# A change to a kernel

A Trainium2 kernel in raw Bass. Each change is traced through the code before it is run; then its result is given, and at the end why.

## The inputs

From the reference program:

~~~python
D_MODEL = 1024
BATCH = 1
SEQ = 256
DEPTH = 1
HEAD_DIM = 64
RWKV_HEADS = 8
RWKV_WIDTH = RWKV_HEADS * HEAD_DIM
MOBA_HEADS = 8
MOBA_WIDTH = MOBA_HEADS * HEAD_DIM
DECAY_LORA = 64
AAA_LORA = 64
GATE_LORA = 160
MOBA_BLOCK = 256
MOBA_TOPK = 3
Q_CHUNK = 64
ROT_DIM = HEAD_DIM // 4
ROPE_THETA = 500000.0
D_FF = 2816
CONV_WIDTH = 3
NORM_EPS = 1e-6
GN_EPS = 64e-5
N_BRANCH = 2
RWKV_IN = 3 * RWKV_WIDTH + DECAY_LORA + AAA_LORA + GATE_LORA
MOBA_IN = 3 * MOBA_WIDTH
GATE_IN = N_BRANCH * D_MODEL
IN_COLS = RWKV_IN + MOBA_IN + GATE_IN
DEPTH_2 = 2
CHUNK = 64
Q_BLOCK = 128
N_MIXERS = 2
N_HEADS = 16
D_ATT = N_HEADS * HEAD_DIM
SSM_GROUP = 16
D_SSM = D_MODEL
N_GROUPS = D_SSM // SSM_GROUP
STATE = 64
_FF_RAW = -(-8 * D_MODEL // 3)
D_FF_2 = -(-_FF_RAW // 256) * 256
N_FOX = (DEPTH_2 + 1) // 2
N_S5 = DEPTH_2 // 2
EPS = 1e-6
DT_MIN = 1e-3
DT_MAX = 1e-1
_drawn_inputs = setup_inputs
def setup_inputs(seed=0):
    out = dict(first_inputs(seed))
    for name, value in second_inputs(seed + 1).items():
        if name != "x":
            out[name + "_2"] = value
    return out
def setup_inputs(seed=0):
    import zlib
    import numpy as np
    out = dict(_drawn_inputs(seed))
    spreads = {}
    factors = {'w_decay_up': 5.408,
     'rwkv_ln_g': 5.681,
     'rwkv_ln_b': 4.033,
     'q_norm_g': 8.0,
     'k_norm_g': 8.0,
     'ffn_conv_b': 3.472,
     'fox_q_gain_2': 4.602,
     'fox_k_gain_2': 4.59,
     's5_lam_re_2': 8.0,
     's5_c_re_2': 2.684,
     's5_c_im_2': 2.681,
     'mix_post_gain_2': 2.981,
     'ffn_pre_gain_2': 2.71,
     'ffn_post_gain_2': 3.9}
    for name, (base, spread) in spreads.items():
        noise = np.random.default_rng([zlib.crc32(name.encode()), seed]).standard_normal(out[name].shape)
        drawn = base * np.exp(spread * noise) if base else spread * noise
        out[name] = jnp.asarray(drawn.astype(out[name].dtype))
    for name, factor in factors.items():
        out[name] = (out[name] * factor).astype(out[name].dtype)
    return out
~~~

## The kernel

This version passes the check below. Parts that the changes do not touch are left out, as marked.

~~~python
from contextlib import ExitStack
import numpy as np
import concourse.bass as bass
from concourse import mybir
ALU = mybir.AluOpType
ACT = mybir.ActivationFunctionType
F32 = mybir.dt.float32
F32R = mybir.dt.float32r
BF16 = mybir.dt.bfloat16
I32 = mybir.dt.int32
AX = mybir.AxisListType.X
P = 128
# ... lines 13 to 68 left out
    def done(self, sem, *event, by=1):
        n = self.counts[id(sem)] = self.counts.get(id(sem), 0) + by
        assert self.values.get(event, (sem, n)) == (sem, n), event
        self.values[event] = (sem, n)
        return sem
    def also(self, event, same_as):
        self.values[event] = self.values[same_as]
    def at(self, *event):
        return self.values[event]
# ... lines 78 to 81 left out
        self.done, self.also = marks.done, marks.also
    def at(self, *event):
        return None, 0
# ... lines 85 to 89 left out
    def wait_ge(self, sem, value):
        if self.seen.get(id(sem), 0) < value:
            self.eng.wait_ge(sem, value)
            self.seen[id(sem)] = value
# ... lines 94 to 113 left out
def order_of_work():
    order = []
    def emit(*piece):
        order.append(piece)
    wps = [Bank(("w", i)) for i in range(4)]
    tps = [Bank(("t", i)) for i in range(4)]
    at = {"load": 0, "split": 0, "use": 0, "piece": 0}
    wpair = [0]
    pending, soon, background, fillers = [], [], [], []
# ... lines 123 to 125 left out
    def bank():
        for _ in range(4):
            b = tps.pop(0)
            tps.append(b)
# ... lines 130 to 145 left out
    def stream(name, nk, acts, after=None, banks=None):
# ... lines 147 to 156 left out
        def beside():
            for g in list(background):
                if next(g, g) is g:
                    background.remove(g)
# ... lines 161 to 202 left out
    def settle():
        while background:
            whole(background.pop(0))
# ... lines 206 to 244 left out
            start_root(ready)
        norm["tok"] = None
        return lambda: do(0), second
    def flat(ready):
        return tuple(e for part in ready for e in part) if isinstance(ready, list) else (ready,)
    def start_root(ready):
        busy = norm["h"]
        r = norm["r"] = norm["r"] + 1
        norm["tok"] = None
        def root():
            for j in range(2):
                emit("square_sum", r, j, flat(ready[j]) + busy)
                yield
            emit("root", r)
            norm["tok"] = r
        background.insert(0, root())
    def take(dst, name, j, c0, w, func, b, extra=()):
        assert norm["tok"] is not None
        emit("take", dst, name, j, c0, w, func, b.name, norm["tok"], extra)
        b.free = (("take", name, j),)
    emit("eps")
    emit("first_loads")
    for c in range(2):
        emit("x_load", c)
        load_next()
    for _ in range(NR - 4):
        load_next()
    emit("tables")
    for _ in range(2):
        load_next()
    x0 = [[(("x_in", c, j),) for c in range(2)] for j in range(2)]
    for kbs in ([0], [1], [2, 3]):
        to_acts("x", x0, main, 8, gain=("norm1_g", 0), kbs=kbs)
        if kbs[0] < 2:
            split_next()
    start_root(x0)
    emit("moba_loads")
    def rope_tables():
        for i in range(3):
            emit("rope_table", i)
            yield
        emit("rope_table", 3)
    def take_heads(kind, i, c, name, dst, banks):
        for j in range(2):
            take(dst, name, j, 512 * c, 512, "Copy", banks[j])
            emit("head_squares", kind, i, c, j, name)
    def heads_T(src, dst, nt_, ready, gain=None, extra=(), kbs=None):
        toks = []
        for kb in kbs or range(nt_ // 2):
            b, p = bank(), new()
            emit("heads_T", p, src, dst, kb, gain, b.name, b.free, [kb_of(ready[j], kb) for j in range(2)], extra)
            b.free = (("heads_T", p),)
            toks.append(("heads_T", p))
        return tuple(toks)
    def attention(kind, nh, qk_t, v_t, step, toks=None):
        ob = None
        toks = [] if toks is None else toks
        for h_ in range(nh + 4):
            if h_ < nh and h_ % 2 == 0:
                bs = [bank(), bank()]
                emit("scores", kind, h_ // 2, [b.name for b in bs], [b.free for b in bs], qk_t)
                for u in range(2):
                    emit("scored", kind, h_ + u, bs[u].name)
                    bs[u].free = (("exp", kind, h_ + u),)
            g = h_ - 4
            if g >= 0:
                if g % 4 == 0:
                    ob = bank()
                    ob.held = True
                    obfree = ob.free
                emit("values", kind, g, ob.name, obfree, v_t)
                if g % 4 == 3:
                    emit("heads_out", kind, g // 4, ob.name)
                    ob.free = (("heads_out", kind, g // 4),)
                    ob.held = False
                    toks.append(("heads_out", kind, g // 4))
            step()
            if 2 <= h_ <= nh + 1:
                g, b = h_ - 2, bank()
                emit("probs_T", kind, g, b.name, b.free)
# ... lines 325 to 344 stand in the diff
    settle()
    emit("shift_zero")
    z_parts, zb_free, zt_free = {}, [(), ()], [()]
    def evacuate(name, banks, w):
        for j in range(2):
            take("zt", name, j, 0, w, "Copy", banks[j], zt_free[0])
    def take_z(name, dst, w, mu0):
        tiles = [(i, min(P, w - i * P)) for i in range((w + P - 1) // P)]
        done = ()
        for kb in range(0, len(tiles), 2):
            n, rows = len(tiles[kb:kb + 2]), tiles[kb:kb + 2][-1][1]
            b, ib = bank(), (kb // 2) % 2
            emit("z_shift", name, dst, kb, n, rows, mu0, ib, b.name, b.free, zb_free[ib])
            b.free = (("z_copy", name, kb),)
            zb_free[ib] = tuple(("z", name, kb, sub) for sub in range(n))
            done += zb_free[ib]
            zt_free[0] = (("z_copy", name, kb),)
            yield
        z_parts[name] = done
    emit("lora_loads")
    def decay_prep():
        emit("lora_acts", z_parts["wl"])
        for kb in range(2):
            bs = [bank(), bank(), bank()]
            emit("lora_up", kb, [b.name for b in bs], [b.free for b in bs], z_parts["wl"])
            for i, b in enumerate(bs):
                b.free = ((("decay", "aaa", "gate")[i], 2 * kb + 1),)
        yield
        emit("decay_scan", z_parts["wl"])
        yield
        emit("decay_exp")
        yield
    def key_prep():
        emit("key_squares", z_parts["wk"])
        yield
        b = bank()
        emit("key_root", b.name, b.free)
        b.free = (("key_sqrt",),)
        yield
        for kb in range(2):
            b = bank()
            emit("key_spread", kb, b.name, b.free)
            b.free = (("kk", kb),)
        yield
        emit("key_mix")
        yield
    def bonus_prep():
        emit("bonus_rk", z_parts["wr"])
        for c in range(2):
            b = bank()
            emit("v_tokens", c, b.name, b.free, z_parts["wv"])
            b.free = (("v_tokens", c),)
        yield
        for kb in range(2):
            b = bank()
            emit("bonus_sum", kb, b.name, b.free, z_parts["wv"])
            b.free = (("bonus", kb),)
        yield
    def rwkv_inputs():
        jobs = []
        def work():
            while jobs and next(jobs[0], jobs) is jobs:
                jobs.pop(0)
        last_z = []
        for name, dst, w, m0, then in (("wl", "lor", 288, 12, decay_prep), ("wk", "zk", 512, 4, key_prep),
                                       ("wr", "zr", 512, 0, None), ("wv", "zv", 512, 8, bonus_prep)):
            g = stream(name, 8, main)
            for _ in range(4):
                next(g)
                work()
                yield "slab"
            banks = whole(g)
            while last_z and last_z[0] not in z_parts:
                work()
                yield "work"
            last_z[:] = [name]
            evacuate(name, banks, w)
            jobs.append(take_z(name, dst, w, m0))
            if then is not None:
                jobs.append(then())
# ... lines 425 to 428 left out
    fillers.append(projections)
    fill(2)
    qk_t = heads_T("mq", "mqT", 4, [("rotate", 0, j) for j in range(2)])
    fill(2)
    qk_t += heads_T("mk", "mkT", 4, [("rotate", 1, j) for j in range(2)])
# ... lines 434 to 445 left out
    fillers.append(gate_slabs)
# ... lines 447 to 510 left out
    fillers.append(branch_b())
# ... lines 512 to 536 left out
    def residual(stage, names, nk, acts, first, between=None):
# ... lines 538 to 543 left out
        if between is not None:
            pending.append(between)
# ... lines 546 to 587 left out
    for i in range(5):
# ... lines 589 to 593 left out
        background.append(conv_tiles(i, 2, "at0", f"ua{i}", 0, "at1", f"ub{i}", 0))
# ... lines 595 to 597 left out
    background.append(conv_tiles(5, 1, "at0", "ut", 0, "at0", "ut", 256))
# ... lines 599 to 608 left out
        done = [[(("post", i, c, j),) for c in range(2)] for j in range(2)]
# ... lines 610 to 620 left out
                emit("post_bias", i, j)
        def half_way(banks):
            take_in(1, 0, banks)
            close(0)
        banks = whole(begun or stream(names[0], nk, acts))
        emit("root_table", i)
        for j in range(2):
            take_in(0, j, banks)
        first, second = turnover(done, *then) if then is not None else (lambda: None, None)
        banks = whole(stream(names[1], nk, acts, {(0, 0): beside_tail, (0, 1): biases, (0, TAIL - 1): half_way, (1, 2): lambda b_: first()}))
        take_in(1, 1, banks)
        close(1)
        gain_free[0] = tuple(("post_times", i, c, j) for c in range(2) for j in range(2))
        norm["h"] = tuple(("post", i, c, j) for c in range(2) for j in range(2))
        return done, second
    def swiglu(l, second, then=None, **more):
        ffn = Acts(f"f{l + 1}")
        sg_free = [(), ()]
        def groups(i, ready):
            to_acts(f"sg{i % 2}", ready, ffn, 4, k0=4 * i)
            sg_free[i % 2] = (ffn.tok[4 * i + 3],)
        for i in range(5):
            name, dst = f"{l}ug{i}", f"sg{i % 2}"
            banks = whole(stream(name, 8, main, {(0, 2): lambda b_: second()} if i == 0 else None))
            for j in range(2):
                take(dst, name, j, 0, 512, "Silu", banks[j], sg_free[i % 2])
            up = f"{l}uu{i}"
            banks = whole(stream(up, 8, main))
            for j in range(2):
                emit("gate_up", dst, name, up, j, 0, 512, banks[j].name)
                banks[j].free = (("gate_up", up, j),)
            pending.append(lambda i=i, up=up: groups(i, [("gate_up", up, j) for j in range(2)]))
        name = f"{l}ut"
        banks = whole(stream(name, 8, main))
        for j in range(2):
            take("sg1", name, j, 0, 256, "Silu", banks[j], sg_free[1])
            emit("gate_up", "sg1", name, name, j, 256, 256, banks[j].name)
            banks[j].free = (("gate_up", name, j),)
        to_acts("sg1", [("gate_up", name, j) for j in range(2)], ffn, 2, k0=20)
        return postnorm([f"{l}dn0", f"{l}dn1"], 22, ffn, then, **more)
    emit("fox_start", x2_all)
    told = {}
    def forget_gates():
        for _ in range(4):
            yield
        emit("forget_split")
        yield
        b = bank()
        b.held = True
        emit("forget_mm", b.name, b.free, tuple(e for k in range(8) for e in both_sides(main.tok[k])))
        while norm["tok"] is None:
            yield
        emit("forget_row", b.name, norm["tok"])
        yield
        emit("forget_take", b.name)
        b.free, b.held = (("forget_take",),), False
        yield
        emit("forget", 0, None)
        yield
        emit("forget", 1, None)
        yield
        emit("forget", 2, None)
        yield
        emit("forget", 3, None)
        yield
        emit("forget", 4, None)
        for n_ in range(3):
            emit("forget_part", n_)
            yield
            if n_ < 2:
                emit("forget_rest", n_)
    background.append(forget_gates())
    for i, name in enumerate(("fq", "fk")):
        for c in range(2):
            banks = whole(stream(f"{name}{c}", 8, main, {(0, 0): lambda b_, f=second: f()} if name == "fq" and c == 0 else None))
            take_heads("f", i, c, f"{name}{c}", name, banks)
    settle()
    b = bank()
    emit("forget_q", b.name, b.free)
    b.free = (("forget_q",),)
# ... lines 701 to 707 stand in the diff
        for j in range(2):
            emit("head_norm", "f", 1, j)
            for kb in (2 * j, 2 * j + 1):
                qk_t.extend(heads_T("fq", "fqT", 8, [("head_norm", "f", 0, j) for j in range(2)], gain="fgq", extra=(("fgq",),), kbs=[kb]))
            yield
        for kb in range(4):
            qk_t.extend(heads_T("fk", "fkT", 8, [("head_norm", "f", 1, j) for j in range(2)], gain="fox_g", kbs=[kb]))
            if kb % 2:
                yield
    background.append(fox_norms())
    for c in range(2):
        banks = whole(stream(f"fv{c}", 8, main))
        for j in range(2):
            take("fv", f"fv{c}", j, 512 * c, 512, "Copy", banks[j])
    settle()
    def fox_gates():
        for c in range(2):
            banks = yield from stream(f"fg{c}", 8, main)
            for j in range(2):
                take("fgt", f"fg{c}", j, 512 * c, 512, "Sigmoid", banks[j])
            yield
    q_o = []
    way_out = stream("fo0", 8, main)
    def gated_heads(kb):
        emit("gated_heads", kb, q_o[kb])
    def gated_ready(kb):
        return [("gated_heads", kb, j) for j in range(2)]
    def fox_out():
        gated_heads(0)
        gated_heads(1)
        yield
        to_acts("fq", gated_ready(0), main, 8, kbs=[0])
        yield
        to_acts("fq", gated_ready(1), main, 8, kbs=[1])
        gated_heads(2)
        yield
        next(way_out)
        yield
        to_acts("fq", gated_ready(2), main, 8, kbs=[2])
        yield
        next(way_out)
        yield
    fillers.append(fox_gates())
    fillers.append(fox_out())
    half = [0]
    def step4():
        half[0] += 1
        if half[0] % 3 == 0 or half[0] > 30:
            fill()
    fox_ready = tuple(qk_t) + (("forget_q",), ("forget_part", 2), ("chead",))
    attention("f", 16, fox_ready, tuple(("take", f"fv{c}", j) for c in range(2) for j in range(2)), step4, q_o)
    gated_heads(3)
    finish()
    next(way_out)
    to_acts("fq", gated_ready(3), main, 8, kbs=[3])
    x3, second = postnorm(["fo0", "fo1"], 8, main, ("ffn_pre", 0), way_out)
    x3_all = tuple(e for j in range(2) for c in range(2) for e in x3[j][c])
    emit("s5_loads", x3_all)
    def s5_tables():
        for i in range(5):
            emit("s5_columns", i, x3_all)
            yield
        yield
        yield
        emit("c_compact")
        yield
        for k in range(3):
            for i in range(3):
                emit("c_power", k, i)
                yield
        for i in range(4):
            b = bank()
            emit("a_rows", i, b.name, b.free)
            b.free = (("a_rows", i),)
            yield
        emit("s5_skip")
        for k in (2, 1, 0):
            for i in range(6):
                emit("b_power", k, i)
                yield
# ... lines 788 to 809 left out
    background.append(s5_tables())
# ... lines 811 to 834 left out
    background.append(last_spread())
    background.append(local_weights())
# ... lines 837 to 839 left out
    soon.append(lambda: u_t[0].extend(heads_T("h", "uT", 8, us_ready, kbs=[0, 1])))
# ... lines 841 to 921 left out
    sg.append(stream("sg1", 8, main, banks=b2))
# ... lines 923 to 943 left out
    soon.append(lambda: (gated(2), gated(3)))
# ... lines 945 to 952 left out
def place(nc, ctx):
# ... lines 954 to 967 left out
    t.st = sb("st", [P, 64])
    t.nt = sb("nt", [P, 4, 64])
    t.bank = {}
    for kind in "wt":
# ... lines 972 to 974 left out
    with ExitStack() as s1:
# ... lines 976 to 989 left out
        t.qkg = sb("qkg", [P, 4, 64], F32, s1)
        t.posi = sb("posi", [P, 2], I32, s1)
        t.rope = sb("rope", [P, 6, 2, 8], F32, s1)
        t.mrs = sb("mrs", [P, 32], F32, s1)
        t.mss = t.st[:, 8:40].rearrange("p (i j h) -> p i j h", i=2, j=2)
        t.mrr = t.mrs[:, :].rearrange("p (i j h) -> p i j h", i=2, j=2)
# ... lines 996 to 1030 left out
        t.at = [sb(f"at{i}", [P, 2, 512], F32, s3) for i in range(2)]
# ... lines 1032 to 1106 left out
def sync_program(eng, nc, t, s, m, A, out, order):
# ... lines 1108 to 1137 left out
    def moba_loads():
        fetch(t.qkg[:, :, :], A["qkg"], s.att, "gains")
# ... lines 1140 to 1166 left out
def scalar_program(eng, nc, t, s, m, order):
# ... lines 1168 to 1203 left out
    def square_sum(r, j, waits):
        wait_all(waits)
        activate(t.h[:, j, :], t.x[:, j, :], ACT.Square, accum_out=t.st[:, j:j + 1]).then_inc(m.done(s.act_out, "square_sum", r, j), 1)
    @part
    def take(dst, name, j, c0, w, func, b, r, extra):
# ... lines 1209 to 1212 left out
        activate(t.dst[dst][:, j, c0:c0 + w], t.bank[b][:, 0:w], f, scale=t.st[:, 2 + j:3 + j]).then_inc(m.done(s.act_out, "take", name, j), 1)
# ... lines 1214 to 1221 left out
    def head_squares(kind, i, c, j, name):
        scratch, src = (t.sq, (t.mq, t.mk)[i]) if kind == "m" else (t.sqj[:, :], (t.fq, t.fk)[i])
        act.wait_ge(*m.at("take", name, j))
        if j:
            act.wait_ge(*m.at("head_sums", kind, i, c, 0))
        elif c:
            act.wait_ge(*m.at("head_sums", kind, i, 0, 1))
        elif i:
            act.wait_ge(*m.at("head_sums", kind, 0, 1 if kind == "f" else 0, 1))
# ... lines 1231 to 1366 left out
    def post_square(i, name, c, j, b):
# ... lines 1368 to 1370 left out
        activate(t.sqj[:, :], t.bank[b][:, :], ACT.Square, accum_out=t.st[:, 40 + 2 * j + c:41 + 2 * j + c]).then_inc(
# ... lines 1372 to 1374 left out
    def root_table(i):
        act.wait_ge(*m.at("eps", 3))
        activate(t.st[:, 54:55], t.eps[:, 0:1], ACT.Sqrt, bias=t.eps[:, 0:1], scale=1.0).then_inc(m.done(s.act_out, "root_table", i), 1)
    @part
    def post_root(i, j):
        act.wait_ge(*m.at("post_square", i, 1, j))
        act.wait_ge(*m.at("post_bias", i, j))
        activate(t.st[:, 48 + j:49 + j], t.st[:, 41 + 2 * j:42 + 2 * j], ACT.Sqrt, bias=t.st[:, 50 + j:51 + j], scale=1.0 / D).then_inc(
# ... lines 1383 to 1472 left out
        act.wait_ge(*m.at("s5_y", kb))
        activate(y2.rearrange("p k (j s) -> p k j s", s=4), t.bank[b][:, :].rearrange("p (k s j) -> p k j s", k=2, s=4), ACT.Gelu_apprx_tanh).then_inc(
            m.done(s.act_out, "s5_gelu", kb), 1)
        act.wait_ge(*m.at("s5_gelu", kb))
        activate(t.acts["a"][0][:, 2 * kb:2 * kb + 2, :], y2, ACT.Copy).then_inc(m.done(s.act_out, "s5_hi", kb), 1)
    @part
    def glu_gate(c, j, b):
        act.wait_ge(*m.at("grp", f"sg{c}", j))
        activate(t.h[:, j, c * 512:(c + 1) * 512], t.bank[b][:, :], ACT.Sigmoid).then_inc(m.done(s.act_out, "glu_gate", c, j), 1)
    @part
    def glu(kb, b, freed):
        act.wait_ge(*m.at("glu_y", kb))
        activate(t.acts["a"][0][:, 2 * kb:2 * kb + 2, :], t.uT[:, 2 * kb:2 * kb + 2, :], ACT.Copy).then_inc(m.done(s.act_out, "glu_hi", kb), 1)
    for name, *args in order:
        if name in do:
            do[name](*args)
def vector_program(eng, nc, t, s, m, order):
    V = nc.vector
    dve = Waiter(eng)
    do = {}
    two_pi = float(2 * np.pi)
    def part(f):
        do[f.__name__] = f
        return f
    def wait_all(events):
        for e in events:
            dve.wait_ge(*m.at(*e))
    def after_last():
        dve.wait_ge(*m.last(s.dve_out))
    def rsqrt(dst, src, n, scale, add, *event):
        mm_, xh, tt = t.nt[:, 0, 0:n], t.nt[:, 1, 0:n], t.nt[:, 2, 0:n]
        y = t.nt[:, 3, 0:n]
        V.tensor_scalar(mm_, src, scale, add, ALU.mult, ALU.add).then_inc(m.done(s.dve_out, "rsqrt_m", *event), 1)
        V.tensor_scalar(xh, src, scale * 0.5, add * 0.5, ALU.mult, ALU.add).then_inc(m.done(s.dve_out, "rsqrt_half", *event), 1)
        dve.wait_ge(*m.at("rsqrt_m", *event))
        V.tensor_scalar(tt.bitcast(I32), mm_.bitcast(I32), 1, None, ALU.logical_shift_right).then_inc(m.done(s.dve_out, "rsqrt_bits", *event), 1)
        dve.wait_ge(*m.at("rsqrt_bits", *event))
        V.tensor_scalar(y.bitcast(I32), tt.bitcast(I32), -1.0, float(RSQ), ALU.mult, ALU.add).then_inc(m.done(s.dve_out, "rsqrt_y", *event), 1)
        for i in range(3):
            after_last()
            V.tensor_tensor(tt, y, y, ALU.mult).then_inc(m.done(s.dve_out, "rsqrt_square", i, *event), 1)
            after_last()
            V.tensor_tensor(tt, tt, xh, ALU.mult).then_inc(m.done(s.dve_out, "rsqrt_xy", i, *event), 1)
            after_last()
            V.scalar_tensor_tensor(dst if i == 2 else y, tt, 1.5, y, ALU.subtract, ALU.mult).then_inc(
                m.done(s.dve_out, *(event if i == 2 else ("rsqrt_step", i, *event))), 1)
    @part
    def split(n):
        w = 2 * SLABS[n][2]
        dve.wait_ge(*m.at("hi", n))
        V.tensor_tensor(t.wlo[n % NR][:, 0:w], t.raw[n % NR][:, 0:w], t.whi[n % NH][:, 0:w].bitcast(F32),
                        ALU.subtract).then_inc(m.done(s.dve_lo, "lo", n), 1)
    @part
    def to_acts(p, src, kb, acts, k, gain, b, freed, ready, extra):
        hi, lo = t.acts[acts]
        if gain is None:
            dve.wait_ge(*m.at("hi_of", p, 1))
            V.tensor_tensor(lo[:, k:k + 2, :], by2(t.bank[b][:, :]), hi[:, k:k + 2, :].bitcast(F32), ALU.subtract).then_inc(
                m.done(s.dve_out, "lo_of", p, 1), 1)
            return
        for sub in range(2):
            dve.wait_ge(*m.at("hi_of", p, 1))
            V.scalar_tensor_tensor(lo[:, k + sub, :], t.bank[b][:, sub * S:(sub + 1) * S], vcol(t, gain[0], gain[1] + sub),
                                   hi[:, k + sub, :].bitcast(F32), ALU.mult, ALU.subtract).then_inc(m.done(s.dve_out, "lo_of", p, sub), 1)
    @part
    def turn_side(p, j, kb, gname, g0, b, freed, ready):
        hi, lo = t.acts["a"]
        for sub in range(2):
            k, cols = 2 * kb + sub, slice(j * P, (j + 1) * P)
            dve.wait_ge(*m.at("hi_of", p, 1))
            V.scalar_tensor_tensor(lo[:, k, cols], t.bank[b][:, sub * P:(sub + 1) * P], vcol(t, gname, g0 + k),
                                   hi[:, k, cols].bitcast(F32), ALU.mult, ALU.subtract).then_inc(m.done(s.dve_out, "lo_of", p, sub), 1)
    @part
    def root(r):
        for j in range(2):
            dve.wait_ge(*m.at("square_sum", r, j))
        rsqrt(t.st[:, 2:4], t.st[:, 0:2], 2, 1.0 / D, 1e-6, "root", r)
    @part
    def rope_table(i):
        posf, ang, trn = t.rope[:, 0, :, 0], t.rope[:, 1, :, :], t.rope[:, 2, :, :]
        tmp8 = t.rope[:, 5, :, :]
        if i == 0:
            dve.wait_ge(*m.at("moba_in"))
            V.tensor_copy(posf, t.posi[:, :]).then_inc(m.done(s.dve_out, "positions"), 1)
            dve.wait_ge(*m.at("tab"))
            after_last()
            for j in range(2):
                V.tensor_scalar(ang[:, j, :], const(t, "invf", 8), posf[:, j:j + 1], None, ALU.mult).then_inc(m.done(s.dve_out, "angles", j), 1)
            after_last()
            V.tensor_scalar(trn, ang, 1 / two_pi, MAGIC, ALU.mult, ALU.add).then_inc(m.done(s.dve_out, "turns"), 1)
        elif i == 1:
            dve.wait_ge(*m.at("turns"))
            V.tensor_scalar(trn, trn, MAGIC, None, ALU.subtract).then_inc(m.done(s.dve_out, "whole_turns"), 1)
            after_last()
            V.scalar_tensor_tensor(ang, trn, -6.28125, ang, ALU.mult, ALU.add).then_inc(m.done(s.dve_out, "reduced_1"), 1)
            after_last()
            V.scalar_tensor_tensor(ang, trn, -(two_pi - 6.28125), ang, ALU.mult, ALU.add).then_inc(m.done(s.dve_out, "reduced"), 1)
        elif i == 2:
            dve.wait_ge(*m.at("reduced"))
            V.tensor_scalar(ang, ang, 3.1415925, -3.1415925, ALU.min, ALU.max).then_inc(m.done(s.dve_out, "rope_angle"), 1)
            after_last()
            V.scalar_tensor_tensor(tmp8, ang, -1.0, ang, ALU.mult, ALU.max).then_inc(m.done(s.dve_out, "rope_abs"), 1)
            after_last()
            V.tensor_scalar(tmp8, tmp8, -1.0, float(np.pi / 2), ALU.mult, ALU.add).then_inc(m.done(s.dve_out, "rope_shifted"), 1)
        else:
            dve.wait_ge(*m.at("moba_in"))
            V.tensor_scalar(t.qkg[:, 0:3:2, :], t.qkg[:, 0:3:2, :], 0.125, None, ALU.mult).then_inc(m.done(s.dve_out, "q_gain"), 1)
    @part
    def head_squares(kind, i, c, j, name):
        scratch, ss = (t.sq, t.mss[:, i, j, :]) if kind == "m" else (t.sqj[:, :], t.fs4[:, i, j, 8 * c:8 * c + 8])
# ... lines 1583 to 1592 stand in the diff
    def head_norm(kind, i, j):
        n = 8 if kind == "m" else 16
# ... lines 1595 to 1601 stand in the diff
        V.tensor_tensor(d, d, wide(r, 64), ALU.mult).then_inc(m.done(s.dve_out, "head_unit", i, j), 1)
        dve.wait_ge(*m.at("q_gain"))
        after_last()
        V.tensor_tensor(d, d, t.qkg[:, i, :].unsqueeze(1).to_broadcast([P, n, 64]), ALU.mult).then_inc(
            m.done(s.dve_out, "head_norm", kind, i, j), 1)
    def softmax_tiles(kind):
        return (t.mmx, t.mnb, t.msum, t.mprob, t.mprobT) if kind == "m" else (t.fmx, t.fnb, t.frs, t.fprob, t.fprobT)
    @part
    def scored(kind, h_, b):
        mx, nb, _, _, _ = softmax_tiles(kind)
        mx, nb = mx[:, h_ % 4, :], nb[:, h_ % 4, :]
        dve.wait_ge(*m.at("scores", kind, h_))
        V.tensor_reduce(mx[:, 0:1], t.bank[b][:, 0:P], AX, ALU.max).then_inc(m.done(s.dve_out, "max_0", kind, h_), 1)
        V.tensor_reduce(mx[:, 1:2], t.bank[b][:, P:3 * P], AX, ALU.max).then_inc(m.done(s.dve_out, "max_1", kind, h_), 1)
        after_last()
        if kind == "f":
            V.tensor_tensor(mx, mx, t.cqt[:, :, h_], ALU.add).then_inc(m.done(s.dve_out, "max_c", h_), 1)
            after_last()
        if h_ >= 4:
            dve.wait_ge(*m.at("probs_T", kind, h_ - 4))
        if kind == "f":
            V.scalar_tensor_tensor(nb, mx, -1.0, t.cqt[:, :, h_], ALU.mult, ALU.add).then_inc(m.done(s.dve_out, "neg_max", kind, h_), 1)
        else:
            V.tensor_scalar(nb, mx, -1.0, None, ALU.mult).then_inc(m.done(s.dve_out, "neg_max", kind, h_), 1)
    @part
    def probs_T(kind, g, b, freed):
        dve.wait_ge(*m.at("probs_T", kind, g))
        if g >= 2:
            dve.wait_ge(*m.at("values", kind, g - 2))
        V.tensor_copy(softmax_tiles(kind)[4][g % 2], t.bank[b][:, 0:3 * P]).then_inc(m.done(s.dve_out, "probT", kind, g), 1)
    @part
    def heads_out(kind, q, ob):
        g = 4 * q + 3
        r4 = softmax_tiles(kind)[2][:, :, g - 3:g + 1]
        dst = t.yb if kind == "m" else t.fq
        dve.wait_ge(*m.at("exp", kind, g))
        V.reciprocal(r4, r4).then_inc(m.done(s.dve_out, "sums_inv", kind, q), 1)
        o4 = t.bank[ob][:, :].rearrange("p (j h d) -> p j h d", j=2, h=4)
        d4 = dst[:, :, (g - 3) * 64:(g + 1) * 64].rearrange("p j (h d) -> p j h d", h=4)
        dve.wait_ge(*m.at("values", kind, g))
        after_last()
        V.tensor_tensor(d4[:, 0], o4[:, 0], wide(r4[:, 0, :], 64), ALU.mult).then_inc(m.done(s.dve_out, "heads_out_0", kind, q), 1)
        V.tensor_tensor(d4[:, 1], o4[:, 1], wide(r4[:, 1, :], 64), ALU.mult).then_inc(m.done(s.dve_out, "heads_out", kind, q), 1)
    @part
    def z_shift(name, dst, kb, n, rows, mu0, ib, b, freed, zfree):
        z_, d = t.zb[ib], t.z[dst][0:rows, kb:kb + n, :]
        dve.wait_ge(*m.at("z_copy", name, kb))
        V.tensor_tensor(d, z_[0:rows, 0:n, 0:S], z_[0:rows, 0:n, 1:S + 1], ALU.subtract).then_inc(m.done(s.dve_out, "z_step", name, kb), 1)
        after_last()
        for sub in range(n):
            V.scalar_tensor_tensor(d[:, sub, :], d[:, sub, :], vcol(t, "rwkv_mu", mu0 + kb + sub, rows), z_[0:rows, sub, 1:S + 1],
                                   ALU.mult, ALU.add).then_inc(m.done(s.dve_out, "z", name, kb, sub), 1)
    @part
    def decay_scan(z):
        wait_all(z)
        V.memset(t.cs[:, :, 0:1], 0.0).then_inc(m.done(s.dve_out, "cs0"), 1)
        one = t.eps[:, 2:3].to_broadcast([P, P])
        dve.wait_ge(*m.at("decay", 3))
        dve.wait_ge(*m.at("eps", 2))
        for i in range(4):
            for c in range(2):
                V.tensor_tensor_scan(t.cs[:, 2 * i + c, 1:P + 1], one, t.tm[:, i, c * P:(c + 1) * P], 0.0, ALU.mult, ALU.add).then_inc(
                    m.done(s.dve_out, "cs", i, c), 1)
    @part
    def decay_exp():
        dve.wait_ge(*m.at("cs", 3, 1))
        V.tensor_tensor(t.Wp[:, :, :], t.cs[:, :, :], t.cs[:, :, 64:65].to_broadcast([P, 8, P + 1]), ALU.subtract).then_inc(
            m.done(s.dve_out, "log_decay"), 1)
        dve.wait_ge(*m.at("Wp"))
        V.reciprocal(t.fac[:, 0, :], t.Wp[:, 1:8:2, 0]).then_inc(m.done(s.dve_out, "fac0"), 1)
        after_last()
        V.tensor_tensor(t.fac[:, 1, :], t.fac[:, 0, :], t.Wp[:, 0:8:2, P], ALU.mult).then_inc(m.done(s.dve_out, "fac"), 1)
    @part
    def key_root(b, freed):
        dve.wait_ge(*m.at("key_sqrt"))
        V.tensor_scalar(t.r8[:, :], t.r8[:, :], 1e-12, None, ALU.max).then_inc(m.done(s.dve_out, "key_norm"), 1)
        after_last()
        V.reciprocal(t.r8[:, :], t.r8[:, :]).then_inc(m.done(s.dve_out, "key_unit"), 1)
    @part
    def key_spread(kb, b, freed):
# ... lines 1682 to 1849 left out
    def post_bias(i, j):
        dve.wait_ge(*m.at("post_square", i, 0, j))
        V.tensor_scalar(t.st[:, 50 + j:51 + j], t.st[:, 40 + 2 * j:41 + 2 * j], 1.0 / D, 1e-6, ALU.mult, ALU.add).then_inc(
            m.done(s.dve_out, "post_bias", i, j), 1)
    @part
    def post_root(i, j):
        a, xh, y, tt = (t.st[:, c + j:c + j + 1] for c in (44, 52, 48, 56))
        dve.wait_ge(*m.at("post_square", i, 1, j))
        V.tensor_tensor(a, t.st[:, 40 + 2 * j:41 + 2 * j], t.st[:, 41 + 2 * j:42 + 2 * j], ALU.add).then_inc(m.done(s.dve_out, "post_sum", i, j), 1)
# ... lines 1859 to 1865 left out
        V.scalar_tensor_tensor(t.st[:, 46 + j:47 + j], tt, 1.5, y, ALU.add, ALU.mult).then_inc(m.done(s.dve_out, "post_root", i, j), 1)
    @part
    def post_add(i, c, j):
# ... lines 1869 to 1871 left out
        V.scalar_tensor_tensor(xs, hs, t.st[:, 46 + j:47 + j], xs, ALU.mult, ALU.add).then_inc(m.done(s.dve_out, "post", i, c, j), 1)
    @part
    def gate_up(dst, name, up, j, c0, w, b):
# ... lines 1875 to 1877 left out
        V.scalar_tensor_tensor(d, t.bank[b][:, c0:c0 + w], t.st[:, 2 + j:3 + j], d, ALU.mult, ALU.mult).then_inc(
# ... lines 1879 to 2110 left out
def gpsimd_program(eng, nc, t, s, m, order):
# ... lines 2112 to 2125 left out
    def rotate(i, j):
        d = heads((t.mq, t.mk)[i][:, j, :], 8)
        x1, x2 = d[:, :, 0:8], d[:, :, 8:16]
        cb = t.rope[:, 4, j, :].unsqueeze(1).to_broadcast([P, 8, 8])
        sb_ = t.rope[:, 3, j, :].unsqueeze(1).to_broadcast([P, 8, 8])
        r4 = [t.rt[:, a, 64 * j:64 * j + 64].rearrange("p (h d) -> p h d", h=8) for a in range(4)]
        pool.wait_ge(*m.at("head_norm", "m", i, j))
        pool.wait_ge(*m.at("rope_sines"))
        if i:
            pool.wait_ge(*m.at("rotate", 0, j))
        for a, (u, c) in enumerate(((x1, cb), (x2, sb_), (x2, cb), (x1, sb_))):
            G.tensor_tensor(r4[a], u, c, ALU.mult).then_inc(m.done(s.pool_out, "rot", i, j, a), 1)
        pool.wait_ge(*m.at("rot", i, j, 3))
        G.tensor_tensor(x1, r4[0], r4[1], ALU.subtract).then_inc(m.done(s.pool_out, "rotate1", i, j), 1)
        G.tensor_tensor(x2, r4[2], r4[3], ALU.add).then_inc(m.done(s.pool_out, "rotate", i, j), 1)
# ... lines 2141 to 2239 left out
    def s5_angle(g, i):
        c, st = t.ct[:, 8 * g:8 * g + 8, :], t.stb[:, 8 * g:8 * g + 8, :]
        if i == 0:
            pool.wait_ge(*m.at("b_power", 0))
            G.tensor_tensor(st, wide(t.pr[:, 13, 8 * g:8 * g + 8], 64), const(t, "iota", 64).unsqueeze(1).to_broadcast([P, 8, 64]),
                            ALU.mult).then_inc(m.done(s.pool_out, "angle", g), 1)
        elif i == 1:
            pool.wait_ge(*m.at("angle_round", g))
            G.tensor_tensor(st, st, c, ALU.subtract).then_inc(m.done(s.pool_out, "angle_rest", g), 1)
# ... lines 2249 to 2272 left out
def tensor_program(eng, nc, t, s, m, order):
# ... lines 2274 to 2394 left out
    def head_sums(src, b, *event):
# ... lines 2396 to 2408 left out
    def key_root(b, freed):
# ... lines 2410 to 2412 left out
        head_sums(t.tm, b, "key_sums")
# ... lines 2414 to 2572 left out
    def y_root(b, freed):
# ... lines 2574 to 2576 left out
        head_sums(t.Y2, b, "y_norms")
# ... lines 2578 to 2604 left out
    def forget_row(b, r):
        pe.wait_ge(*m.at("root", r))
        for j in range(2):
            mm = T.matmul(t.bank[b][0:16, S + j * P:S + (j + 1) * P], t.st[:, 2 + j:3 + j].to_broadcast([P, 16]), t.con[:, 0:P], start=True, stop=True)
# ... lines 2609 to 2711 left out
        self.dve_lo, self.dve_out = make("dve_lo"), make("dve_out")
# ... lines 2713 to 2771 left out
def arrays_of(inputs):
# ... lines 2773 to 2792 left out
    out["qkg"] = np.stack([rows(I["q_norm_g"]), rows(I["k_norm_g"]), rows(I["q_norm_g"]), rows(I["k_norm_g"])], 1)
# ... lines 2794 to 2859 left out
~~~

## The check

Each version is built for the chip and then run in the instruction-level simulator with its race detector on. The run must end, and the outputs must be finite and agree with the reference within bounds. A version can fail by a data race, a semaphore race, a deadlock, NaN or inf, wrong values, a read of memory that it has not written, or a refusal by the build. The simulator fills memory that was never written with NaN and refuses most reads of bytes that still belong to an earlier tile.

## Change 1, to the kernel above

~~~diff
--- before.py
+++ after.py
@@ -325,20 +325,19 @@
                 b.free = (("probT", kind, g),)
             step()
         return toks
+    def rotate(i):
+        emit("head_roots", "m", i)
+        yield
+        for j in range(2):
+            emit("head_norm", "m", i, j)
+            emit("rotate", i, j)
+            yield
     for i, name in enumerate(("mq", "mk")):
         banks = whole(stream(name, 8, main))
         take_heads("m", i, 0, name, name, banks)
         if i == 0:
             background.append(rope_tables())
-    def rotate():
-        emit("head_roots", "m")
-        yield
-        for i in range(2):
-            for j in range(2):
-                emit("head_norm", "m", i, j)
-                emit("rotate", i, j)
-                yield
-    background.append(rotate())
+        background.append(rotate(i))
     banks = whole(stream("mv", 8, main))
     for j in range(2):
         take("mv", "mv", j, 0, 512, "Copy", banks[j])
@@ -701,7 +700,7 @@
     qk_t = []
     def fox_norms():
         yield
-        emit("head_roots", "f")
+        emit("head_roots", "f", 1)
         for j in range(2):
             emit("head_norm", "f", 0, j)
             yield
@@ -1583,10 +1582,10 @@
         dve.wait_ge(*m.at("head_squares", kind, i, c, j))
         V.tensor_reduce(ss, heads(scratch, 8), AX, ALU.add).then_inc(m.done(s.dve_out, "head_sums", kind, i, c, j), 1)
     @part
-    def head_roots(kind):
-        dve.wait_ge(*m.at("head_sums", kind, 1, 0 if kind == "m" else 1, 1))
+    def head_roots(kind, i):
+        dve.wait_ge(*m.at("head_sums", kind, i, 0 if kind == "m" else 1, 1))
         if kind == "m":
-            rsqrt(t.mrs[:, :], t.st[:, 8:40], 32, 1.0 / 64, 1e-6, "head_roots", "m")
+            rsqrt(t.mrs[:, 16 * i:16 * i + 16], t.st[:, 8 + 16 * i:24 + 16 * i], 16, 1.0 / 64, 1e-6, "head_roots", "m", i)
         else:
             rsqrt(t.frr[:, :], t.fss[:, :], 64, 1.0 / 64, 1e-6, "head_roots", "f")
     @part
@@ -1595,7 +1594,7 @@
         dst = ((t.mq, t.mk) if kind == "m" else (t.fq, t.fk))[i]
         r = (t.mrr if kind == "m" else t.fr4)[:, i, j, :]
         d = heads(dst[:, j, :], n)
-        dve.wait_ge(*m.at("head_roots", kind))
+        dve.wait_ge(*(m.at("head_roots", "m", i) if kind == "m" else m.at("head_roots", "f")))
         if kind == "f":
             V.tensor_tensor(d, d, wide(r, 64), ALU.mult).then_inc(m.done(s.dve_out, "head_norm", kind, i, j), 1)
             return
~~~

### Trace

1. The hunks, in order.
 - Emission: `rotate()` becomes `rotate(i)`. It is appended to `background` inside the `mq`/`mk` loop, so `rotate(0)` is queued directly after `rope_tables()` and before stream `mk`.
 - `fox_norms`: `emit("head_roots", "f", 1)`.
 - Vector `head_roots(kind, i)`: waits for `head_sums` of that i. For "m" it runs rsqrt on `t.st[:, 8+16i:24+16i]` into `t.mrs[:, 16i:16i+16]` with n = 16, event `("head_roots","m",i)`.
 - Vector `head_norm`: waits on the per-i event for "m" and on the old event for "f".

2. Slices.
 - `t.mss = t.st[:, 8:40].rearrange("p (i j h) ...", i=2, j=2)` gives h = 8, so one i spans 16 columns. i=0 is st 8..23 and i=1 is st 24..39.
 - `8 + 16 * i : 24 + 16 * i` gives 8:24 and 24:40. `t.mrr` has the same layout over 32 columns, so `mrs` 0:16 and 16:32 match `t.mrr[:, i, j, :]`.
 - Scratch `t.nt[:, k, 0:16]` lies inside the 64 columns. Shapes agree.

3. Are the sums written before the root reads them?
 - `head_roots("m", 0)` waits for `head_sums m 0 0 1`. That is the last sum for i=0, and it follows the j=0 sum on the vector semaphore. The increments come from vector instructions in queue order, and that engine's queue is strict FIFO.
 - The i=1 sums are written into st 24..39, disjoint from what root 0 reads. This closes on `t.mss[:, i, j, :]`.

4. Event names.
 - rsqrt ends with `m.done(s.dve_out, *event)`, here `("head_roots","m",i)`, and `head_norm` asks for `m.at("head_roots", "m", i)`.
 - For "f", the call passes i=1, the wait is on `head_sums f 1 1 1` as before, and the event stays `("head_roots","f")`.
 - The inner events `("rsqrt_m", "head_roots", "m", i)` differ for each i, so the assert in `done` is not met twice with different values.

5. Does normalising `t.mq` early disturb `head_squares` on `mq`? `head_norm("m", 0, j)` rewrites `t.mq[:, j, :]`. It comes after `head_roots m 0`, hence after `head_sums m 0 0 1`, and each sum waits for its `head_squares`. The squares of i=1 read `t.mk`. No unordered access here.

6. Order of emission after the change. `beside()` is:
 `for g in list(background): if next(g, g) is g: background.remove(g)`
 Each call advances every queued generator once, in list order. After `take_heads` for `mq`, the list ends with [rope_tables, rotate(0)]. The loop then runs stream `mk`. Run by hand:
 - pass 1: `rope_table 0`; `head_roots m 0`.
 - pass 2: `rope_table 1`; `head_norm m 0 0`, `rotate 0 0`.
 - pass 3: `rope_table 2`; `head_norm m 0 1`, `rotate 0 1`.
 - pass 4: `rope_tables` leaves its loop and emits `rope_table 3`; `rotate(0)` ends.
 The lines of `stream` that call `beside` are left out. The result depends only on at least two passes falling before `settle()`, not on their exact number.

7. What does `head_norm` need from the rope tables? For "m", the vector part continues past the first multiply:
 `V.tensor_tensor(d, d, wide(r, 64), ALU.mult)...("head_unit", i, j)`
 `dve.wait_ge(*m.at("q_gain"))`
 Who increments that? In vector `rope_table`, i = 0, 1 and 2 take the first three branches. Only the `else` branch, i = 3, holds
 `V.tensor_scalar(t.qkg[:, 0:3:2, :], ... 0.125 ...).then_inc(m.done(s.dve_out, "q_gain"), 1)`.
 So `q_gain` is produced by the vector engine itself, in the piece emitted at pass 4.

8. Could that wait be satisfied anyway?
 - The vector program is built by `for name, *args in order`, so its stream contains `head_norm m 0 0` (pass 2), then `rope_table 2`, `head_norm m 0 1` and `rope_table 3`.
 - The value recorded for `q_gain` is the running count of `dve_out` at that later instruction. `dve_out` counts the vector's own work, and every increment up to that value comes from vector instructions. When the engine stands at the wait, only the instructions before it have counted. `head_unit 0 0` is the last of those, so the count is short by at least the `head_norm` result and all of `rope_table 2`.
 - `Waiter.wait_ge` emits the wait because `seen` is lower than the value. The wait is on the queue of the engine that must produce the value, so it is never met.

9. Does anything close it?
 - Earlier, `rotate` was appended only after stream `mk` had ended, so `rope_tables` had that whole stream's passes to emit its four pieces, and `q_gain` lay ahead. The moved append removes that distance.
 - Could `settle()` drain the list one generator at a time first? It runs `whole(background.pop(0))`, which would be safe, but it comes after streams `mk` and `mv`, whose work advances `background` in lockstep.
 - List order gives `rope_tables` only half a pass of lead over `rotate(0)`. It needs four passes against two.
 - An earlier `root()` generator inserted at index 0 changes nothing between these two.

10. The rest.
 - Pool `rotate` waits for `head_norm` and `rope_sines`. It would block behind the same vector wait and adds no separate cause. The producer of `rope_sines` is in left-out lines.
 - `rotate(1)` is queued after `mk` and would find `rope_table 3` emitted already, given four passes in stream `mk`. Pool's `rot` scratch for i=1 waits for `rotate 0 j`.
 - The reuse of `t.nt` by two successive rsqrt calls is on one in-order engine, with the last read completed through `after_last()` before the final step. The `fox` hunk is neutral.

11. Weighing. The slices, event names and data ordering hold. The one fault is certain on every timing, because it lies in program order: vector `head_norm m 0 0` waits on `dve_out` for `q_gain`, which the same queue issues two passes later. The vector engine should stop there, and the scalar, tensor and Pool engines pile up behind it. No wrong value or race is expected first. The forecast is a deadlock.

Verdict before the run: it deadlocks (chance of passing: 4 in 100).

### Result

The version deadlocked.

~~~text
DeadlockException: Deadlock detected!
simulate(): machine quiescent with 22 timeline(s) still parked — deadlock:
  core 0 I-2567: parked on SemWait { wait: SyncWait { sync_type: semaphore, id: 105, ant_name: Some("dve_out"), wait_mode: sem_ge_imm, wait_value: Some(51), wait_reg: None }, receive_overhead_ns: 7 }
  core 0 I-4856: parked on SemWait { wait: SyncWait { sync_type: semaphore, id: 105, ant_name: Some("dve_out"), wait_mode: sem_ge_imm, wait_value: Some(45), wait_reg: None }, receive_overhead_ns: 8 }
  core 0 I-5188: parked on SemWait { wait: SyncWait { sync_type: semaphore, id: 104, ant_name: Some("dve_lo"), wait_mode: sem_ge_imm, wait_value: Some(9), wait_reg: None }, receive_overhead_ns: 12 }
[cut]
~~~

## Trying a fix

Steps 6 to 8 found it. `dve_out` 51 fits `q_gain`, seven increments after `head_unit` at 44; the parked 45 fits Pool's wait for `head_norm`. `dve_lo` 9 likely queues behind; the message is cut. `rotate(0)` must follow `rope_table 3`; chaining guarantees that without counting passes.

~~~diff
--- before.py
+++ after.py
@@ -285,4 +285,5 @@
             yield
         emit("rope_table", 3)
+        yield from rotate(0)
     def take_heads(kind, i, c, name, dst, banks):
         for j in range(2):
@@ -338,5 +339,6 @@
         if i == 0:
             background.append(rope_tables())
-        background.append(rotate(i))
+        else:
+            background.append(rotate(i))
     banks = whole(stream("mv", 8, main))
     for j in range(2):
~~~

`rope_table 3` now precedes `head_norm m 0 0` in every program, so `q_gain` is issued before its wait. `rotate` is defined before the generator runs, and `rotate(1)` still starts after stream `mk`. If that stream has few passes, the chain runs on into `mv`, ahead of `rotate(1)` in the list. The remaining risk is a left-out reader, or memory shared with `t.mq` or `t.rt` now that they are used earlier; that seems small. Chance of passing: 88 in 100.

The patched version passed the check.

The run confirms that the deadlock is gone and nothing hidden by it failed; the patched version was not run on a chip. It cures the fault. "`rotate(0)` must follow `rope_table 3`" is too strong: only `head_norm` waits for `q_gain`. So the chain gives up emitting `head_roots m 0` beside the tables. Holding back only the `head_norm` pieces would keep that. "If that stream has few passes" rests on left-out lines. So does the order for `rotate(1)`: it is not chained, and its `head_norm` pieces still need enough passes before them for `rope_table 3` to be emitted.

## Why change 1 failed

The rule: where a wait in an in-order queue counts on an instruction of that same queue, the instruction must be emitted before the wait. It rests on the printed code and on the strict FIFO that the Trainium skill states for VectorE. Before the change, `rotate` was queued only after stream `mk`, which gave the tables time to be emitted. A chip would hang too: the wait cannot be met.

The trace in hindsight. The forecast was right and for the real cause. Steps 6 to 8 decided it: the hand-run passes, the `else` branch and the same-queue count.

Step 10 is false in "the last read completed through `after_last()` before the final step": the final `scalar_tensor_tensor` itself reads `tt` and `y`. The reuse is still ordered, since the next rsqrt first writes only `mm_` and `xh`, and waits for `rsqrt_m` before writing `tt`.

Step 6 rests on left-out lines of `stream` for where `beside` is called, and step 10 on an assumed four passes in `mk` and on the unseen `rope_sines` producer. The patched version shows no further deadlock there in its own order of emission, in which `rotate(0)` follows the tables.

To carry over. When a background generator is queued earlier beside others that advance in lockstep, write out the merged order for each engine and check that every wait on that engine's own semaphore comes after the instructions whose increments it counts.
